# A change to a kernel

A Trainium2 kernel in raw Bass. Each change is traced through the code before it is run; then its result is given, and at the end why.

## The inputs

From the reference program:

~~~python
D_MODEL = 1024
BATCH = 1
SEQ = 512
DEPTH = 2
N_MIXERS = 2
PLE_DIM = 256
CONV_DIM = D_MODEL
CONV_WIDTH = 31
HEAD_DIM = 64
HEADS_PER_GROUP = 8
DILATION_GROUPS = ((128, 1), (512, 4), (2048, 16))
N_GROUPS = len(DILATION_GROUPS)
QKV_DIM = N_GROUPS * HEADS_PER_GROUP * HEAD_DIM
ATTN_OUT_DIM = HEADS_PER_GROUP * HEAD_DIM
BLOCK = 128
ROPE_THETA = 500000.0
ROT_DIM = HEAD_DIM // 4
EPS = 1e-6
NEG_INF = -1e30
N_CONV_LAYERS = (DEPTH + 1) // 2
N_ATTN_LAYERS = DEPTH // 2
OUT_SCALE = (2.0 * DEPTH) ** -0.5
PLE_SCALE = 0.5
DEPTH_2 = 1
CHUNK = 64
ATT_HEADS = 8
ATT_KV_HEADS = 2
ATT_HEAD_DIM = 64
IDX_HEADS = 8
IDX_HEAD_DIM = 64
TOPK_MAX = 256
Q_BLOCK = 128
MLSTM_HEADS = 4
MLSTM_QK_DIM = 64
MLSTM_V_DIM = 128
CONV_WIDTH_2 = 4
MIX_A = ATT_HEADS * ATT_HEAD_DIM
MIX_B = MLSTM_HEADS * MLSTM_V_DIM
D_FF = 2816
D_IN = sum(SPLIT_WIDTHS)
_drawn_inputs = setup_inputs
def setup_inputs(seed=0):
    out = dict(first_inputs(seed))
    for name, value in second_inputs(seed + 1).items():
        if name != "x":
            out[name + "_2"] = value
    return out
def setup_inputs(seed=0):
    import zlib
    import numpy as np
    out = dict(_drawn_inputs(seed))
    spreads = {}
    factors = {'norm_g': 7.191,
     'conv_dw_b': 5.406,
     'conv_ln_g': 8.0,
     'conv_ln_b': 8.0,
     'attn_q_norm': 8.0,
     'attn_k_norm': 8.0,
     'ple_norm_g': 33.731,
     'ffn1_norm_2': 5.276,
     'mix_norm_2': 3.849,
     'q_norm_2': 94.389,
     'k_norm_2': 92.637,
     'idx_k_norm_2': 112.232,
     'conv_b_2': 28.871,
     'b_i_2': 200.0,
     'b_f_2': 39.472,
     'm_head_norm_2': 64.0,
     'ffn2_norm_2': 23.702}
    for name, (base, spread) in spreads.items():
        noise = np.random.default_rng([zlib.crc32(name.encode()), seed]).standard_normal(out[name].shape)
        drawn = base * np.exp(spread * noise) if base else spread * noise
        out[name] = __import__('jax').numpy.asarray(drawn.astype(out[name].dtype))
    for name, factor in factors.items():
        out[name] = (out[name] * factor).astype(out[name].dtype)
    return out
~~~

## The kernel

This version passes the check below. Parts that the changes do not touch are left out, as marked.

~~~python
from collections import defaultdict
from contextlib import ExitStack, contextmanager
import numpy as np
import concourse.bass as bass
from concourse import mybir
P = 128
S = 512
D = 1024
KC = D // P
RING = 4
AHEAD = 3
EPS = 1e-6
NEG = -1e30
TAKEN = -3e38
CONV_W = 31
D_FF = 2816
FF = D_FF // P
HEAD = 64
# ... lines 19 to 40 left out
CONSTS = {"ones": 0, "ident": 128, "head_ones": 256, "diag_block": 384, "diag_causal": 512}
# ... lines 42 to 46 left out
FFN_TILES = [e for part, (a, b) in enumerate(SPANS) for e in
             [(m, half) for m in range(a, b) for half in range(2)] + [("down", part, m) for m in range(KC)]]
FFN_NO = {e: n for n, e in enumerate(FFN_TILES)}
JOINS = FF - PLAIN
QUARTER = D // 2
# ... lines 52 to 59 left out
JOINED = {TILES0[stage] + FFN_NO[m, half]: JOINS * f + m - PLAIN
          for f, stage in enumerate(FFNS) for m in range(PLAIN, FF) for half in range(2)}
BARRIERS = ()
PAIR_CLEARED = 1
# ... lines 64 to 73 stand in the diff
PAD = 32
class Counts:
    def __init__(self):
        self.n, self.rate, self.i = defaultdict(int), {}, None
    def at(self, sem, off=0):
# ... lines 79 to 84 left out
    def up(self, sem, by=1):
        self.n[sem] = self.n.get(sem, 0) + by
        return self.at(sem)
    @contextmanager
    def repeat(self, eng, times, rates):
        before = dict(self.n)
# ... lines 91 to 95 left out
        made = {s: v - before.get(s, 0) for s, v in self.n.items() if v != before.get(s, 0)}
# ... lines 97 to 125 left out
WINDOW = 2 * P
QB = P // NQ
TIMES = {"chunk": 4 * len(QK_TILES), "unit": 4 * UNITS, "pair": 4 * PAIRS}
def build(nc, weights, x_in, ple_in, pos_in, params_in, consts_in, masks_in, out, spill):
    ctx = ExitStack()
    with ctx:
        def sb(name, shape, dt=F32):
            return ctx.enter_context(nc.sbuf_tensor(name, shape, dt))
        def sem(name):
            return ctx.enter_context(nc.semaphore(name))
        sb("edge", [P, LINE - LINE // 4])
        X = sb("X", [P, KC, S])
        def scope(*specs):
            with ExitStack() as s:
                return [s.enter_context(nc.sbuf_tensor(n, sh, dt)) for n, sh, dt in specs]
# ... lines 141 to 146 left out
        w_hi = sb("w_hi", [P, RING, D], F32R)
        w_lo = sb("w_lo", [P, RING, D])
# ... lines 149 to 151 left out
        tmp = sb("tmp", [P, 2, S])
# ... lines 153 to 156 left out
        ps = ctx.enter_context(nc.psum_tensor("ps", [P, 8, S], F32))
        def const(name, n=P):
            return con[:, CONSTS[name]:CONSTS[name] + n]
        def col(name, j=0, n=1):
            return par[:, PARAMS[name] + j:PARAMS[name] + j + n]
        ident = const("ident")
        ones = const("ones")
        head_ones = const("head_ones")
        with ExitStack() as s_first:
            ex, at_C, at_S = [s_first.enter_context(nc.sbuf_tensor(n, [P, S], F32)) for n in ("ex", "at_C", "at_S")]
            G_hi, G_lo, pl_P1 = scope(("G_hi", [P, KC, S], F32R), ("G_lo", [P, KC, S], F32R),
                                      ("pl_P1", [P, KC, S], F32))
# ... lines 169 to 178 stand in the diff
            (at_raw, at_pair, at_mask, at_T, at_SG, at_Sm, at_PT, at_Yh, at_Yl, at_V, at_st) = scope(
                ("at_raw", [P, 12, S], F32), ("at_pair", [P, 2, S], F32), ("at_mask", [P, 4, S], F32),
                ("at_T", [P, 2, S], F32), ("at_SG", [P, 2, S], F32),
                ("at_Sm", [P, 2, S], F32), ("at_PT", [P, 2, PT_COLUMNS], F32),
                ("at_Yh", [P, 4, S], F32R), ("at_Yl", [P, 4, S], F32R), ("at_V", [P, 6, S], F32), ("at_st", [P, 4, 4], F32))
        mid_hi, mid_lo, B_hi, B_lo, w_sum, s_hi, s_lo = scope(
# ... lines 185 to 187 left out
        _, x_first, _, x_second = scope(
            ("mid_first", [P, PLAIN, S], F32), ("x_first", [P, 4, S], F32), ("mid_second", [P, KC - 4, S], F32),
            ("x_second", [P, 4, S], F32))
        m_hi, m_lo = scope(("m_hi", [P, KC, S], F32R), ("m_lo", [P, KC, S], F32R))
        with ExitStack() as s_mix:
            def keep(n, sh, dt):
                return s_mix.enter_context(nc.sbuf_tensor(n, sh, dt))
# ... lines 195 to 199 left out
            with ExitStack() as s_ml:
                ml_U, ml_k, ml_m, ml_h, ml_EB, ml_cT = [s_ml.enter_context(nc.sbuf_tensor(n, sh, F32)) for n, sh in (
# ... lines 202 to 208 left out
        landed = [sem(f"landed{i}") for i in range(RING)]
# ... lines 210 to 215 left out
        lo_landed = [sem(f"lo_landed{i}") for i in range(RING)]
        tile_done = sem("tile_done")
        read_out = sem("read_out")
        ended = {e: sem(f"ended_{e}") for e in ("act", "dve", "pe", "pool")}
        act_chain = sem("act_chain")
        dve_chain = sem("dve_chain")
# ... lines 222 to 234 left out
        x_new = sem("x_new")
        scaled = sem("scaled")
        var_done = sem("var_done")
# ... lines 238 to 248 stand in the diff
        y_done = sem("y_done")
        rs_done = sem("rs_done")
        tmp_done = sem("tmp_done")
# ... lines 252 to 300 left out
        def stage_end(eng, own, k, stage):
# ... lines 302 to 309 left out
            eng.drain().then_inc(ended[own], 1)
# ... lines 311 to 385 left out
        def region(m, i):
            return ps[:, 4 * (m % 2) + REGIONS.index(i), 0:HALF]
# ... lines 388 to 391 left out
                return (B_hi if high else B_lo)[:, i, :].rearrange("p (b s) -> p b s", b=4)
            return (H_hi if high else H_lo)[:, 2 * (i - 3):2 * (i - 3) + 2, :].rearrange("p a (b s) -> p (a b) s", b=2)
        def raw_operand(i):
# ... lines 395 to 407 stand in the diff
                sp.dma_start(X[:, 2 * q:2 * q + 2, :], x_in[:, 2 * q:2 * q + 2, :]).then_inc(x_loaded[q], 16)
            for u in range(RING):
                sp.dma_start(w_raw[:, u, :], weights[u]).then_inc(landed[u], 16)
# ... lines 411 to 415 left out
            for n in range(RING, n_tiles):
                sp.wait_ge(lo_landed[n % RING], 16 * (n // RING))
                if n - RING in JOINED:
                    sp.wait_ge(w_summed, JOINED[n - RING] + 1)
                sp.dma_start(w_raw[:, n % RING, :], weights[n % N_TILES]).then_inc(landed[n % RING], 16)
# ... lines 421 to 425 left out
        def _(pool):
            def low(n):
                u = n % RING
                pool.wait_ge(hi_done, n + 1)
                width = QUARTER if n in JOINED and n - 1 in JOINED and JOINED[n - 1] == JOINED[n] else D
# ... lines 431 to 458 stand in the diff
            pool.wait_ge(dve_out, PAIR_CLEARED)
            for c in range(4):
                for j in range(SLOTS):
                    if j in QK_TILES:
                        i = QK_TILES.index(j)
# ... lines 464 to 472 left out
                    low(first + SLOTS * c + j)
            for n in range(first + 4 * SLOTS, sum(TILES)):
                low(n)
        @block.scalar
        def _(act):
            k = Counts()
            k.up(x_summed)
            def link(instr):
                instr.then_inc(act_chain, 1)
                act.wait_ge(act_chain, k.up(act_chain))
            def copy(out_ap, in_ap):
                return act.activation(out_ap, in_ap, ACT.Copy)
            def prep_hi():
# ... lines 486 to 488 left out
                if n >= RING:
                    act.wait_ge(tile_done, k.at("prep", 1 - RING))
                return copy(w_hi[:, s, :], w_raw[:, s, :])
            def prep_low():
                s = k.n.get("prep", 0) % RING
                act.activation(w_lo[:, s, :].bitcast(F32R), w_raw[:, s, :], ACT.Copy, scale=-1.0).then_inc(hi_done, 1)
# ... lines 495 to 508 left out
            def guess(bank, scale, made=None, times=1):
                made = x_totalled if made is None else made
                act.wait_ge(made, k.up(made, times))
                if k.n.get(r0_done, 0):
                    act.wait_ge(rs_done, k.at(r0_done))
                act.activation(r0[:, :], ps[:, bank, :], ACT.Ln, bias=col("eps"), scale=scale).then_inc(ln_done, 1)
                act.wait_ge(ln_done, k.up(ln_done))
                act.activation(r0[:, :], r0[:, :], ACT.Exp, scale=-0.5).then_inc(r0_done, 1)
                k.up(r0_done)
            def guess_var():
                act.wait_ge(var_done, k.up(var_done))
                link(act.activation(r0[:, :], var[:, :], ACT.Ln))
                act.activation(r0[:, :], r0[:, :], ACT.Exp, scale=-0.5).then_inc(r0_done, 1)
# ... lines 522 to 530 left out
            def new_x(m, n, hi, gain, made, order=None):
                act.wait_ge(made, k.up(made))
                if hi is not None:
                    for j in range(m, m + n):
# ... lines 535 to 537 left out
                        act.activation(dst, src, ACT.Copy, scale=col(gain, j)).then_inc(split_hi, 1)
                        k.up(split_hi)
                square_x(m, n)
            def split(dst, src_slot=None, src=None):
                act.wait_ge(tmp_done, k.up(tmp_done))
                copy(dst, tmp[:, src_slot, :] if src is None else src).then_inc(split_hi, 1)
# ... lines 544 to 549 left out
            def ple(hi, gain, order=None):
# ... lines 551 to 553 left out
                for u in range(KC):
                    k.up(tile_done)
                    act.wait_ge(read_out, k.up(read_out))
                    act.activation(sq[:, u % 2, :], tmp[:, u % 2, :], ACT.Sigmoid).then_inc(gated, 1)
# ... lines 558 to 580 left out
            def ffn(f, last_adds):
# ... lines 582 to 597 left out
                def mid_high(m):
                    act.wait_ge(tmp_done, k.up(tmp_done))
                    copy(mid_hi[:, m % KC, :], tmp[:, m % 2, :]).then_inc(split_hi, 1)
                    k.up(split_hi)
                def sums_high(m):
# ... lines 603 to 606 left out
                    copy(s_hi[:, m % 2, :], quarters(w_sum, 0, 3)).then_inc(sum_hi, 1)
                def fourth_high(m):
                    u = (join_tile(f, m) + 1) % RING
                    copy(quarters(w_hi[:, u, :], 1), quarters(w_sum, 3)).then_inc(sum_hi, 1)
                def keep(m, to, of, product):
                    act.wait_ge(product_done, PRODUCTS * join_no(f, m) + product)
                    copy(half(to, m), region(m, of)).then_inc(product_kept, 1)
                def period(m):
# ... lines 615 to 626 left out
                    copy(half(rx, m), region(m, 4)).then_inc(product_kept, 1)
# ... lines 628 to 682 left out
            for j in range(2):
                act.activation(tmp[:, j, :], X[:, 6 + j, :], ACT.Square).then_inc(first_squared, 1)
            prep_hi().then_inc(first_hi, 1)
            act.wait_ge(par_loaded, 16)
            guess(7, 1.0 / D, first_totalled)
            prep_low()
            prep_hi().then_inc(first_hi, 1)
            prep_low()
            for c in range(KC):
                split(H_hi[:, c, :], c % 2)
                if c in (1, 4):
# ... lines 694 to 731 stand in the diff
                    prep()
                if c in PLE_AT:
                    m = PLE_AT.index(c)
                    act.wait_ge(ple_loaded, 32)
                    copy(pl_hi[:, m, :], pl_raw[:, m, :])
                    act.activation(pl_lo[:, m, :].bitcast(F32R), pl_raw[:, m, :], ACT.Copy, scale=-1.0)\
                        .then_inc(ple_hi, 1)
                act.wait_ge(tile_done, CONV_DONE["g", c])
                act.activation(cv_G[:, c, :], ps[:, 4, :], ACT.Silu).then_inc(gate_out, 1)
                k.up(gate_out)
            prep()
            prep()
            k.up(y_done, KC)
            stage_end(act, "act", k, 0)
            begin(k, 1)
            def projected(t):
                act.wait_ge(tile_done, k.up(tile_done) if t else TILES0[1])
                for q in range(2):
# ... lines 750 to 752 left out
                    copy(dst, src).then_inc(read_out, 1)
# ... lines 754 to 761 left out
            act.wait_ge(y_done, k.at(y_done))
# ... lines 763 to 789 left out
            def angles(u):
                if u == KC - 1:
                    act.wait_ge(angles_done, 2)
                    act.activation(at_S[:, :], at_C[:, :], ACT.Sin).then_inc(angles_used, 1)
                    act.wait_ge(angles_used, 1)
                    act.activation(at_C[:, :], rp[:, 4, :], ACT.Sin).then_inc(angles_used, 1)
# ... lines 796 to 805 left out
            def exps(a, n):
                for u in pair_units(n):
                    act.wait_ge(m_done, UNITS * a + u + 1)
                    st, probs = at_st[:, u % 4, :], unit_home(a, u)
                    act.activation(probs, probs, ACT.Exp, bias=st[:, 1:2], accum_out=st[:, 2:3]).then_inc(e_done, 1)
            def turned_out(a, n):
# ... lines 812 to 814 left out
                for u in pair_units(n):
# ... lines 816 to 821 left out
                    copy(home[:, NQ * HEAD:PT_COLUMNS], turned[:, WINDOW:S]).then_inc(pt_done, 1)
            def values_out(pair, v):
                act.wait_ge(v_turned, GROUPS * pair + v + 1)
                copy(at_V[:, 3 * (pair % 2) + v, :], ps[:, 1, :]).then_inc(v_copied, 1)
# ... lines 826 to 1075 left out
        def _(dve):
            k = Counts()
            k.up(x_summed)
            def link(instr):
                instr.then_inc(dve_chain, 1)
                dve.wait_ge(dve_chain, k.up(dve_chain))
# ... lines 1082 to 1164 left out
            def adds_to_x(parts, scale, hi, lo, gain, squared=True, between=None, moved=()):
# ... lines 1166 to 1174 left out
                for u in range(KC):
# ... lines 1176 to 1178 left out
                    first = parts and u < KC - 1
# ... lines 1180 to 1187 left out
            def ffn(f, gain, last_adds):
# ... lines 1189 to 1212 left out
                def sources(m):
                    n = join_tile(f, m)
                    first, second = w_raw[:, n % RING, :], w_raw[:, (n + 1) % RING, :]
# ... lines 1216 to 1233 left out
                def fourth_low(m):
                    u = (join_tile(f, m) + 1) % RING
                    dve.wait_ge(sum_hi, 2 * join_no(f, m) + 2)
                    dve.tensor_tensor(quarters(w_lo[:, u, :], 1).bitcast(F32R), quarters(w_sum, 3),
                                      quarters(w_hi[:, u, :], 1).bitcast(F32), ALU.subtract).then_inc(sum_lo, 1)
                def out(m, to, n, a, b):
                    dve.tensor_tensor(to[:, m % 2, HALF * n:HALF * n + HALF], a, b, ALU.add).then_inc(outs_made, 1)
# ... lines 1241 to 1313 left out
                for part, (a, b) in enumerate(SPANS):
# ... lines 1315 to 1332 left out
            for _ in range(4):
                dve.drain().then_inc(read_out, 1)
            dve.drain().then_inc(x_summed, 1)
# ... lines 1336 to 1343 stand in the diff
                dve.tensor_tensor(t[:, 0, :], t[:, 0, :], t[:, 1, :], ALU.add).then_inc(first_summed, 1)
            prep()
            prep()
            dve.wait_ge(par_loaded, 16)
            newton(7, 1.0 / D, rx, first_totalled)
# ... lines 1349 to 1390 stand in the diff
            stage_end(dve, "dve", k, 0)
# ... lines 1392 to 1398 stand in the diff
                    prep()
            prep()
            newton(7, 1.0 / D, rs, sq_used, KC)
            for c in range(KC + 2):
                if c < KC:
                    dve.scalar_tensor_tensor(tmp[:, c % 2, :], cv_Y[:, c, :], col("ln_g", c), rs[:, :], ALU.mult,
                                             ALU.mult).then_inc(tmp_done, 1)
                    k.up(tmp_done)
                if 0 <= c - 1 < KC:
                    dve.wait_ge(act_out, k.up(act_out))
                    dve.tensor_tensor(cv_Y[:, c - 1, :], sq[:, (c - 1) % 2, :], cv_G[:, c - 1, :], ALU.mult)\
                        .then_inc(tmp_done, 1)
                    k.up(tmp_done)
                if c >= 2:
                    split(H_lo[:, c - 2, :], cv_Y[:, c - 2, :], H_hi[:, c - 2, :])
# ... lines 1414 to 1463 left out
            def masked_pair(a, n):
# ... lines 1465 to 1467 left out
                for u in pair_units(n):
                    st = at_st[:, u % 4, :]
                    link(dve.tensor_tensor_reduce(
                        out=unit_home(a, u), in0=ps[:, score_bank(a, u), :], in1=at_mask[:, unit_rows(u)[1], :],
                        scale=HEAD ** -0.5, scalar=TAKEN, op0=ALU.add, op1=ALU.max, accum_out=st[:, 0:1]))
# ... lines 1473 to 1771 left out
        def _(pe):
            k = Counts()
            k.up(x_summed)
            def tile(groups, arriving=None, room=None, between=None):
                s = k.n.get("tile", 0) % RING
                k.up("tile")
                pe.wait_ge(lo_landed[s], k.up(lo_landed[s], 16))
                for bank, first, last, blocks in groups:
                    if room is not None and bank in room:
                        pe.wait_ge(read_out, room[bank])
                    for n, (b, x_hi, x_lo) in enumerate(blocks):
                        if between is not None:
                            between(n)
                        if arriving is not None:
                            pe.wait_ge(split_lo, arriving[n])
                        wh = w_hi[:, s, b * P:(b + 1) * P]
                        wl = w_lo[:, s, b * P:(b + 1) * P].bitcast(F32R)
                        for q, (w, x) in enumerate(((wh, x_hi), (wh, x_lo), (wl, x_hi))):
                            mm = pe.matmul(ps[:, bank, :], w, x, start=first and n == 0 and q == 0,
                                           stop=last and n == len(blocks) - 1 and q == 2,
                                           skip_group_check=between is not None)
                mm.then_inc(tile_done, 1)
            def two_tiles(banks, hi, lo, arriving, order, first_done=None):
# ... lines 1795 to 1797 left out
                for which, b in order:
# ... lines 1799 to 1803 left out
                    for q, (w, x) in enumerate(((wh, hi), (wh, lo), (wl, hi))):
                        mm = pe.matmul(ps[:, banks[which], :], w, x[:, b, :], start=b == 0 and q == 0,
# ... lines 1806 to 1810 left out
            def first_tiles(arriving, late):
# ... lines 1812 to 1814 left out
                for n in range(KC + late):
                    for s in range(2):
# ... lines 1817 to 1823 left out
                        if n >= late:
# ... lines 1825 to 1827 left out
                            mm = pe.matmul(ps[:, s, :], w_lo[:, s, b * P:(b + 1) * P].bitcast(F32R), H_hi[:, b, :],
# ... lines 1829 to 1833 left out
            def held_back(late, filling):
                first, second = [(0, b) for b in range(KC)], [(1, b) for b in range(KC)]
# ... lines 1836 to 1854 left out
            def norm(bank=4):
                pe.wait_ge(x_summed, k.at(x_summed))
                pe.matmul(ps[:, bank, :], ones, var[:, :], start=True, stop=True).then_inc(x_totalled, 1)
# ... lines 1858 to 1871 left out
            def ffn(f):
                stage = FFNS[f]
                def product(m, w, wl, i, of, begins):
                    for b in range(4):
                        at = slice(b * P, (b + 1) * P)
                        xh, xl = operand(True, i)[:, b, :], operand(False, i)[:, b, :]
                        for q, (a, x) in enumerate(((w[:, at], xh), (w[:, at], xl), (wl[:, at].bitcast(F32R), xh))):
                            mm = pe.matmul(region(m, of), a, x, start=begins and b == 0 and q == 0,
                                           stop=b == 3 and q == 2, skip_group_check=True)
                    return mm
                def joined(m):
                    no = join_no(f, m)
                    first, second = k.n["tile"] % RING, (k.n["tile"] + 1) % RING
# ... lines 1885 to 1897 left out
                    pe.wait_ge(lo_landed[second], second_lo)
# ... lines 1899 to 1902 left out
                    product(m, *tile_quarter(second, 0), 0, 0, True).then_inc(product_done, 1)
                    pe.wait_ge(lo_landed[first], first_lo)
                    x_operand(1)
                    bank_read(1)
                    product(m, *tile_quarter(first, 1), 1, 2, True).then_inc(product_done, 1)
# ... lines 1908 to 1910 left out
                    product(m, *sums(1), 3, 5, True).then_inc(product_done, 1)
                    pe.wait_ge(product_kept, COPIES * no + 1)
                    x_operand(4)
                    product(m, *sums(2), 4, 0, False).then_inc(product_done, 1)
                    x_operand(5)
                    bank_read(3)
                    product(m, *tile_quarter(first, 0), 5, 4, True).then_inc(tile_done, 1)
                    pe.wait_ge(product_kept, COPIES * no + 2)
                    pe.wait_ge(sum_lo, 2 * no + 2)
                    product(m, *tile_quarter(second, 1), 2, 5, False).then_inc(tile_done, 1)
                    pe.wait_ge(product_kept, COPIES * no + 3)
                    x_operand(6)
                    product(m, *sums(0), 6, 0, False).then_inc(product_done, 1)
# ... lines 1924 to 1930 left out
                made = k.n[split_lo]
                for part, (a, b) in enumerate(SPANS):
# ... lines 1933 to 1936 left out
                    for m in range(KC):
                        pe.wait_ge(read_out, adds + max(0, m - 3))
                        tile([(m % 4, True, True, blocks(mid_hi, mid_lo, n=b - a))],
                             None if m else [made + a + n + 1 for n in range(b - a)])
                k.up(split_lo, FF)
            begin(k, 0)
            def keep_running(times):
                for _ in range(times):
                    pe.matmul(ps[:, 6, 0:P], ones, ones, start=True, stop=True)
            pe.wait_ge(ones_made, 1)
            keep_running(13)
            pe.wait_ge(first_squared, 1)
# ... lines 1949 to 1955 stand in the diff
            pe.wait_ge(first_summed, 2)
            pe.matmul(ps[:, 7, :], ones, cv_acc[:, 0, :], start=False, stop=True).then_inc(first_totalled, 1)
            keep_running(24)
            def project(t, at, room):
                pe.wait_ge(read_out, room)
                tile([(at + m, True, True, blocks(pl_hi, pl_lo.bitcast(F32R), n=2, at=2 * (t // 2), first=2 * m))
# ... lines 1962 to 1968 left out
            for c in range(KC):
                if c + 1 < KC:
                    a = 2 * ((c + 1) % 2)
                    if c:
                        pe.wait_ge(read_out, READ0[0] + c)
                    tile([(a, True, True, blocks(H_hi, H_lo))])
                    tile([(a + 1, True, True, blocks(H_hi, H_lo))])
# ... lines 1976 to 2009 stand in the diff
            for c in range(KC):
                sum_squares(c, KC, 7)
            k.up(r0_done)
# ... lines 2013 to 2055 left out
            def pair_scores(a, n):
# ... lines 2057 to 2063 left out
                for g in (1, 2):
                    for b in (3, 2, 1, 0):
                        for u in pair_units(n):
                            mm = far_scores(a, u, g, b)
                mm.then_inc(s_done, 1)
            def two_values(a, first):
# ... lines 2070 to 2073 left out
                pe.wait_ge(pt_done, UNITS * a + first + 2)
                r = unit_rows(first)[1]
                for b in (4, 5, 0, 1, 2, 3):
                    for u in (first, first + 1):
# ... lines 2078 to 2080 left out
                        mm = pe.matmul(ps[rows, 6, r * P + q0:r * P + q1],
                                       at_V[:, 3 * (a % 2) + g, v * P + rows.start:v * P + rows.stop],
                                       turned_home(a, u)[:, BAND_AT[b]:BAND_AT[b] + q1 - q0], start=b == 4, stop=b == 3,
                                       skip_group_check=True)
                        if b == 3:
                            mm.then_inc(o_done, 1)
            def turn_probs(a, u):
                pe.wait_ge(p_done, UNITS * a + u + 1)
                probs = unit_home(a, u)
                for n, b in enumerate((1, 0, 2, 3)):
                    mm = pe.transpose(ps[:, turned_bank(u), n * P:(n + 1) * P], probs[:, b * P:(b + 1) * P], ident)
                mm.then_inc(t_done, 1)
# ... lines 2093 to 2097 left out
            def turn_values(c, g):
# ... lines 2099 to 2103 left out
                for b in range(NQ):
                    v = value_rows(c, g)
                    mm = pe.transpose(ps[:, 1, b * P:(b + 1) * P], v[:, b * P:(b + 1) * P], ident)
                mm.then_inc(v_turned, 1)
            def first_projection(n, pairs):
                s = (k.n["tile"] + n // 2) % RING
                for b in pairs:
                    at = (4 * (n % 2) + b) * P
                    wh, wl = w_hi[:, s, at:at + P], w_lo[:, s, at:at + P].bitcast(F32R)
                    for q, (w, x) in enumerate(((wh, at_Yh), (wh, at_Yl), (wl, at_Yh))):
                        mm = pe.matmul(ps[:, n, :], w, x[:, b, :], start=b == 0 and q == 0, stop=b == 3 and q == 2,
                                       skip_group_check=True)
                return mm
            def total():
# ... lines 2118 to 2179 left out
            for n in range(4):
                mm = first_projection(n, (3,))
# ... lines 2182 to 2279 left out
            for s_ in range(15):
# ... lines 2281 to 2290 left out
                if phase == 0 and h < MH:
# ... lines 2292 to 2296 left out
                    for n in range(2):
                        mm = pe.matmul(ps[:, 5 - n, :],
# ... lines 2299 to 2301 left out
                if phase == 1 and h < MH:
                    pe.wait_ge(max_copied, h + 1)
                    pe.wait_ge(qk_copied, MH)
                    for b in range(NQ):
                        mm = pe.matmul(flat(ps[:, 4:7, :])[:, key_block(b)], ml_k[:, h, b * P:(b + 1) * P],
                                       ml_U[0:HEAD, h, b * P:S], start=True, stop=True)
                    mm.then_inc(kq_made, 1)
                if phase == 2 and h < MH:
                    if h:
                        pe.wait_ge(h_done, h)
                    for b in range(NQ):
                        pe.wait_ge(kq_done, NQ * h + b + 1)
                        for bank, w in ((2, ml_U[:, 4 + h, b * P:(b + 1) * P]), (3, ones)):
                            mm = pe.matmul(ps[:, bank, P * b:S], w, ml_E[:, key_block(b)], start=b == 0,
                                           stop=b == NQ - 1, skip_group_check=True)
                    mm.then_inc(sums_made, 1)
                if s_ == 9:
                    pe.wait_ge(var_done, k.at(var_done))
                    pe.wait_ge(read_out, k.at(read_out, -1))
                    for b in range(NQ):
                        mm = pe.transpose(ps[:, 7, b * P:(b + 1) * P], ds_kvi[:, 2, b * P:(b + 1) * P], ident)
# ... lines 2323 to 2350 left out
            for step in range(SPARSE_PAIRS):
                both = [(u, *SPARSE_UNITS[u]) for u in (2 * step, 2 * step + 1)]
                for u, _, _, b in both:
                    pe.wait_ge(p_done, k.up(p_done))
                    for kb in range(b + 1):
                        mm = pe.transpose(ps[:, 6 + u % 2, kb * P:(kb + 1) * P],
                                          ds_P[:, u % 2, kb * P:(kb + 1) * P], ident)
                    mm.then_inc(t_done, 1)
# ... lines 2359 to 2365 left out
                for kb in range(b + 1):
                    for u, c, half, _ in both:
                        rows = slice(HEAD * half, HEAD * half + HEAD)
                        mm = pe.matmul(ps[rows, 2 + b % 2, c * P:(c + 1) * P],
                                       ds_kvi[:, 2, kb * P + rows.start:kb * P + rows.stop],
                                       ds_PT[:, u % 2, kb * P:(kb + 1) * P], start=kb == 0, stop=kb == b,
                                       skip_group_check=True)
                        if kb == b:
                            mm.then_inc(o_done, 1)
# ... lines 2375 to 2424 left out
def _arrays(x, p, positions, norm_g, conv_w_in, conv_dw, conv_dw_b, conv_ln_g, conv_ln_b, conv_w_out, attn_w_in,
# ... lines 2426 to 2431 left out
    at = [0]
# ... lines 2433 to 2451 left out
    t, first_ple = _tiles(conv_w_in[0]), wide(ple_w_proj[0])
    for kind, c in CONV_ORDER:
        if kind == "p":
# ... lines 2455 to 2461 stand in the diff
            n = KC * "asg".index(kind) + c
            put(t[n:n + 1])
    put(first_ple[1:])
# ... lines 2465 to 2473 left out
    q, kk, v, iq, ik, iw, mx, mv, mi, mf, mo, ga, gb = np.split(
        w, np.cumsum([512, 128, 128, 512, 64, 8, 512, 512, 4, 4, 512, D]), axis=1)
    small = np.zeros((D, P), f)
# ... lines 2477 to 2498 left out
    taps = np.concatenate([conv_dw[0], conv_dw_b[0][None]])
# ... lines 2500 to 2531 left out
    which, key_res, key_l = (v.reshape(1, 1, WINDOW) for v in np.meshgrid(np.arange(2), np.arange(4), np.arange(QB), indexing="ij"))
# ... lines 2533 to 2545 left out
~~~

## The check

Each version is built for the chip and then run in the instruction-level simulator with its race detector on. The run must end, and the outputs must be finite and agree with the reference within bounds. A version can fail by a data race, a semaphore race, a deadlock, NaN or inf, wrong values, a read of memory that it has not written, or a refusal by the build. The simulator fills memory that was never written with NaN and refuses most reads of bytes that still belong to an earlier tile.

## Change 1, to the kernel above

~~~diff
--- before.py
+++ after.py
@@ -64,10 +64,11 @@
 PI = 3.1415925
 ROUND = 1.5 * 2.0 ** 23
 TURN = (6.28125, 0.0019350051879882812, 3.019916e-07)
-NEAR_TAPS = 3
 PLE_AT = (2, 3, 4, 5)
-PE_TAPS = [tuple(range(2, 2 + NEAR_TAPS))] * (KC - 1) + [tuple(range(2, 2 + KC))]
-DVE_TAPS = [tuple(t for t in range(CONV_W) if t not in taps) for taps in PE_TAPS]
+POOL_TAPS = tuple(range(2, 10))
+LAST_TAPS = tuple(range(10, 14))
+DVE_TAPS = [tuple(t for t in range(CONV_W) if t not in POOL_TAPS and (c < KC - 1 or t not in LAST_TAPS))
+            for c in range(KC)]
 CONV_ORDER = [("a", 0), ("s", 0)] + [e for c in range(KC) for e in
                                      ([("a", c + 1), ("s", c + 1)] if c + 1 < KC else []) + [("g", c)]] + [("p", 0), ("d", KC - 1)]
 CONV_DONE = {e: n + 1 for n, e in enumerate(CONV_ORDER)}
@@ -169,10 +170,9 @@
             with ExitStack() as s_conv:
                 cv_Y, cv_G, pl_raw, pl_hi, pl_lo = [s_conv.enter_context(nc.sbuf_tensor(n, [P, m, S], dt)) for n, m, dt in (
                     ("cv_Y", KC, F32), ("cv_G", KC, F32), ("pl_raw", 4, F32), ("pl_hi", 4, F32R), ("pl_lo", 4, F32))]
-                cv_sg, cv_a, cv_yh, cv_yl, cv_acc, cv_dg = scope(
-                    ("cv_sg", [P, 2, S], F32), ("cv_a", [P, 2, S], F32), ("cv_yh", [P, 2, PAD + S], F32R),
-                    ("cv_yl", [P, 2, PAD + S], F32), ("cv_acc", [P, 2, S], F32),
-                    ("cv_dg", [P, 4, NEAR_TAPS * P], F32R))
+                cv_sg, cv_a, cv_yh, cv_yl, cv_acc = scope(
+                    ("cv_sg", [P, 2, S], F32), ("cv_a", [P, 2, PAD + S], F32), ("cv_yh", [P, PAD + S], F32R),
+                    ("cv_yl", [P, PAD + S], F32), ("cv_acc", [P, 2, S], F32))
                 pl_P0, pl_half = scope(("pl_P0", [P, KC, S], F32), ("pl_half", [P, 4, S], F32))
             _, _, _, rp = scope(("rp_Y", [P, KC, S], F32), ("rp_G", [P, KC, S], F32), ("rp_raw", [P, 4, S], F32),
                                 ("rp", [P, 5, S], F32))
@@ -238,11 +238,8 @@
         gate_out = sem("gate_out")
         taps_begun = sem("taps_begun")
         y_hi = sem("y_hi")
-        tap_hi = sem("tap_hi")
-        tap_low = sem("tap_low")
-        diag_made = sem("diag_made")
-        diag_out = sem("diag_out")
-        sum_landed = sem("sum_landed")
+        pool_summed = sem("pool_summed")
+        channels_added = sem("channels_added")
         ple_hi = sem("ple_hi")
         ple_lo = sem("ple_lo")
         y_lo = sem("y_lo")
@@ -395,13 +392,12 @@
             return quarter(*((0, 0), (1, 0), (1, 1), (0, 1), (1, 1), (1, 0), (0, 0))[i])
         def quarters(t, first, n=1):
             return t[:, QUARTER * first:QUARTER * (first + n)]
-        def running_sums(c):
-            return (cv_acc, tmp)[c % 2]
-        def tap_col(low, c, t):
-            at = 256 * low + 32 * c + CONV_W - 1 - t
-            return ex[:, at:at + 1]
-        def diag(c, low, n):
-            return cv_dg[:, 2 * (c % 2) + low, n * P:(n + 1) * P]
+        def sum_bank(c, n):
+            return ps[:, 5 + (2 * c + 2 + n) % 3, :]
+        def shifted(c, t):
+            return cv_a[:, c % 2, PAD - t:PAD - t + S]
+        def tap_col(c, t):
+            return col("taps", 32 * c + CONV_W - 1 - t)
         @block.sync
         def _(sp):
             for q in (2, 3):
@@ -431,28 +427,42 @@
                 pool.dma_start(w_lo[:, u, 0:width], w_raw[:, u, 0:width], accum_op=ALU.add).then_inc(lo_landed[u], 16)
             pool.dma_start(con[:, P:NCONST], consts_in[:, P:NCONST]).then_inc(con_loaded, 16)
             first = TILES0[4] + AHEAD + 1
-            def y_low(c):
-                pool.wait_ge(y_hi, c + 1)
-                pool.dma_start(cv_yl[:, c % 2, PAD:PAD + S], cv_a[:, c % 2, :], accum_op=ALU.add).then_inc(y_lo, 16)
+            def y_low():
+                pool.wait_ge(y_hi, 1)
+                pool.dma_start(cv_yl[:, PAD:PAD + S], shifted(KC - 1, 0), accum_op=ALU.add).then_inc(y_lo, 16)
+            def pool_taps(c, a, b):
+                for t in POOL_TAPS[a:b]:
+                    if t == POOL_TAPS[1]:
+                        pool.wait_ge(taps_begun, 2 * c + 2)
+                    else:
+                        pool.wait_ge(pool_summed, (len(POOL_TAPS) - 1) * c + POOL_TAPS.index(t) - 1)
+                    acc = cv_acc[:, c % 2, :]
+                    pool.scalar_tensor_tensor(acc, shifted(c, t), tap_col(c, t), acc, ALU.mult, ALU.add)\
+                        .then_inc(pool_summed, 1)
             def channel_sum(c):
                 pool.wait_ge(y_done, c + 1)
-                if c == 0:
-                    pool.dma_start(at_C[:, :], cv_Y[:, c, :]).then_inc(sum_landed, 16)
-                else:
-                    pool.wait_ge(sum_landed, 16 * c)
-                    pool.dma_start(at_C[:, :], cv_Y[:, c, :], accum_op=ALU.add).then_inc(sum_landed, 16)
+                if c > 1:
+                    pool.wait_ge(channels_added, c - 1)
+                pool.tensor_tensor(at_C[:, :], cv_Y[:, 0, :] if c == 1 else at_C[:, :], cv_Y[:, c, :], ALU.add)\
+                    .then_inc(channels_added, 1)
             def ple_low(m):
                 pool.wait_ge(ple_hi, m + 1)
                 pool.dma_start(pl_lo[:, m, :], pl_raw[:, m, :], accum_op=ALU.add).then_inc(ple_lo, 16)
             for n in range(RING):
                 low(n)
             for c in range(KC):
-                y_low(c)
-                for n in range(3 if c < KC - 1 else 2):
-                    low(RING + 3 * c + n)
+                if c == KC - 1:
+                    y_low()
+                pool_taps(c, 1, 4)
+                low(RING + 3 * c)
+                pool_taps(c, 4, 6)
+                low(RING + 3 * c + 1)
+                pool_taps(c, 6, 8)
+                if c < KC - 1:
+                    low(RING + 3 * c + 2)
                 if c in PLE_AT:
                     ple_low(PLE_AT.index(c))
-                if c:
+                if c > 1:
                     channel_sum(c - 1)
             for n in range(RING + 3 * KC - 1, first):
                 low(n)
@@ -694,38 +704,25 @@
                     prep_hi()
                 if c in (2, 5):
                     prep_low()
-            copy(ex[:, 0:256].bitcast(F32R), col("taps", 0, 256)).then_inc(tap_hi, 1)
-            act.wait_ge(tap_hi, 1)
-            act.wait_ge(tap_low, 1)
             def conv_gate(c):
                 act.wait_ge(tile_done, CONV_DONE["s", c])
                 act.activation(cv_sg[:, c % 2, :], ps[:, 2 * (c % 2) + 1, :], ACT.Sigmoid).then_inc(gated, 1)
                 k.up(gated)
-            def make_diag(c):
-                if c >= 2:
-                    act.wait_ge(diag_out, c - 1)
-                for n, t in enumerate(PE_TAPS[c]):
-                    for low in range(2):
-                        last = act.activation(diag(c, low, n), ident, ACT.Copy, scale=tap_col(low, c, t))
-                last.then_inc(diag_made, 1)
             act.preload_act_table_set("sigmoid_and_others")
             conv_gate(0)
             for c in range(KC):
                 act.wait_ge(read_out, k.up(read_out))
                 if c >= 2:
                     act.wait_ge(y_done, c - 1)
-                acc = running_sums(c)
-                for n, t in enumerate(DVE_TAPS[c][0:2]):
-                    act.activation(acc[:, n, t:S], cv_a[:, c % 2, 0:S - t], ACT.Copy if n else ACT.Identity,
-                                   bias=0.0 if n else col("taps", 32 * c + CONV_W),
-                                   scale=col("taps", 32 * c + CONV_W - 1 - t)).then_inc(taps_begun, 1)
-                copy(cv_yh[:, c % 2, PAD:PAD + S], cv_a[:, c % 2, :])
-                act.activation(cv_yl[:, c % 2, PAD:PAD + S].bitcast(F32R), cv_a[:, c % 2, :], ACT.Copy, scale=-1.0)\
-                    .then_inc(y_hi, 1)
-                k.up(y_hi)
+                act.activation(sum_bank(c, 0), shifted(c, 0), ACT.Identity, bias=col("taps", 32 * c + CONV_W),
+                               scale=tap_col(c, 0)).then_inc(taps_begun, 1)
+                act.activation(cv_acc[:, c % 2, :], shifted(c, POOL_TAPS[0]), ACT.Copy,
+                               scale=tap_col(c, POOL_TAPS[0])).then_inc(taps_begun, 1)
+                if c == KC - 1:
+                    copy(cv_yh[:, PAD:PAD + S], shifted(c, 0))
+                    act.activation(cv_yl[:, PAD:PAD + S].bitcast(F32R), shifted(c, 0), ACT.Copy, scale=-1.0)\
+                        .then_inc(y_hi, 1)
                 prep()
-                if c < KC - 1:
-                    make_diag(c)
                 prep()
                 if c < KC - 1:
                     conv_gate(c + 1)
@@ -1336,8 +1333,9 @@
             begin(k, 0)
             dve.memset(ones, 1.0).then_inc(ones_made, 1)
             for y in (cv_yh, cv_yl):
-                dve.memset(y[:, :, 0:PAD].bitcast(F32), 0.0)
-            for q, t in ((0, cv_a), (1, cv_acc)):
+                dve.memset(y[:, 0:PAD].bitcast(F32), 0.0)
+            dve.memset(cv_a[:, :, 0:PAD], 0.0)
+            for q, t in ((0, cv_a[:, :, PAD:PAD + S]), (1, cv_acc)):
                 dve.wait_ge(x_loaded[q], 16)
                 x = X[:, 2 * q:2 * q + 2, :]
                 link(dve.tensor_tensor(t[:, :, :], x, x, ALU.mult))
@@ -1349,42 +1347,39 @@
             normed("norm_g0")
             prep()
             prep()
-            dve.wait_ge(tap_hi, 1)
-            dve.tensor_tensor(ex[:, 256:512], col("taps", 0, 256), ex[:, 0:256], ALU.subtract).then_inc(tap_low, 1)
-            def add_sums(c):
-                acc = running_sums(c)
+            def join(c):
+                total = tmp[:, c % 2, :]
                 dve.wait_ge(dve_chain, k.at(dve_chain))
-                link(dve.tensor_tensor(acc[:, 0, 1:S], acc[:, 0, 1:S], acc[:, 1, 1:S], ALU.add))
-            def add_diag(c):
+                dve.wait_ge(pool_summed, (len(POOL_TAPS) - 1) * (c + 1))
+                link(dve.tensor_tensor(total, sum_bank(c, 0), cv_acc[:, c % 2, :], ALU.add))
                 if c < KC - 1:
-                    dve.wait_ge(diag_out, c + 1)
+                    dve.tensor_tensor(cv_Y[:, c, :], sum_bank(c, 1), total, ALU.add).then_inc(y_done, 1)
                 else:
+                    link(dve.tensor_tensor(total, sum_bank(c, 1), total, ALU.add))
                     dve.wait_ge(tile_done, CONV_DONE["d", c])
-                dve.tensor_tensor(cv_Y[:, c, :], running_sums(c)[:, 0, :], ps[:, 5, :], ALU.add).then_inc(y_done, 1)
+                    dve.tensor_tensor(cv_Y[:, c, :], ps[:, 5, :], total, ALU.add).then_inc(y_done, 1)
                 k.up(y_done)
             for c in range(KC):
                 dve.wait_ge(gated, k.up(gated))
-                a = cv_a[:, c % 2, :]
-                if c >= 2:
-                    dve.wait_ge(y_lo, 16 * (c - 1))
-                dve.tensor_tensor(a, ps[:, 2 * (c % 2), :], cv_sg[:, c % 2, :], ALU.mult).then_inc(read_out, 1)
+                dve.tensor_tensor(shifted(c, 0), ps[:, 2 * (c % 2), :], cv_sg[:, c % 2, :], ALU.mult)\
+                    .then_inc(read_out, 1)
                 dve.wait_ge(read_out, k.up(read_out))
-                k.up(y_hi)
                 if c:
-                    add_sums(c - 1)
-                    add_diag(c - 1)
-                for n, t in enumerate(DVE_TAPS[c]):
-                    if n < 2:
-                        dve.wait_ge(taps_begun, 2 * c + n + 1)
-                        continue
-                    w = col("taps", 32 * c + CONV_W - 1 - t)
-                    acc = running_sums(c)[:, n % 2, t:S]
-                    if n > 3:
+                    join(c - 1)
+                first, second, *others = DVE_TAPS[c]
+                dve.tensor_scalar(sum_bank(c, 1), shifted(c, second), tap_col(c, second), None, ALU.mult)\
+                    .then_inc(dve_chain, 1)
+                k.up(dve_chain)
+                for n, t in enumerate(others):
+                    acc = sum_bank(c, n % 2)[:, t:S]
+                    if n == 0:
+                        dve.wait_ge(taps_begun, 2 * c + 1)
+                    else:
                         dve.wait_ge(dve_chain, k.at(dve_chain, -1))
-                    dve.scalar_tensor_tensor(acc, a[:, 0:S - t], w, acc, ALU.mult, ALU.add).then_inc(dve_chain, 1)
+                    dve.scalar_tensor_tensor(acc, cv_a[:, c % 2, PAD:PAD + S - t], tap_col(c, t), acc, ALU.mult, ALU.add)\
+                        .then_inc(dve_chain, 1)
                     k.up(dve_chain)
-            add_sums(KC - 1)
-            add_diag(KC - 1)
+            join(KC - 1)
             for _ in range(RING + 3 * KC - 1 - k.n["prep"]):
                 prep()
             k.up(gate_out, KC)
@@ -1392,7 +1387,7 @@
             begin(k, 1)
             dve.wait_ge(pe_out, k.up(pe_out))
             for c in range(KC):
-                dve.scalar_tensor_tensor(cv_Y[:, c, :], ps[:, 6, :], -1.0 / D, cv_Y[:, c, :], ALU.mult, ALU.add)\
+                dve.scalar_tensor_tensor(cv_Y[:, c, :], ps[:, 4, :], -1.0 / D, cv_Y[:, c, :], ALU.mult, ALU.add)\
                     .then_inc(n_done, 1)
                 k.up(n_done)
                 if c in (3, 6):
@@ -1949,7 +1944,7 @@
             for j in range(2):
                 pe.matmul(ps[:, 7, :], ones, sq[:, j, :], start=j == 0, stop=False)
             pe.wait_ge(first_summed, 1)
-            pe.matmul(ps[:, 7, :], ones, cv_a[:, 0, :], start=False, stop=False)
+            pe.matmul(ps[:, 7, :], ones, cv_a[:, 0, PAD:PAD + S], start=False, stop=False)
             for j in range(2):
                 pe.wait_ge(first_squared, 2 + j)
                 pe.matmul(ps[:, 7, :], ones, tmp[:, j, :], start=False, stop=False)
@@ -1976,34 +1971,24 @@
                 if c:
                     pe.wait_ge(gate_out, c)
                 tile([(4, True, True, blocks(H_hi, H_lo))])
-                if c:
-                    pe.wait_ge(y_done, c)
-                if c < KC - 1:
-                    pe.wait_ge(y_lo, 16 * (c + 1))
-                shifted = [[y[:, c % 2, PAD - t:PAD - t + S] for y in (cv_yh, cv_yl.bitcast(F32R))] for t in PE_TAPS[c]]
                 if c == KC - 1:
                     pe.wait_ge(ple_lo, 64)
                     project(0, 0, READ0[0] + KC)
-                    pe.wait_ge(y_lo, 16 * (c + 1))
-                    tile([(5, True, True, [(n, yh, yl) for n, (yh, yl) in enumerate(shifted)])])
-                else:
-                    pe.wait_ge(diag_made, c + 1)
-                    for n, (yh, yl) in enumerate(shifted):
-                        for q, (low, y) in enumerate(((0, yh), (0, yl), (1, yh))):
-                            mm = pe.matmul(ps[:, 5, :], diag(c, low, n), y, start=n == 0 and q == 0,
-                                           stop=n == NEAR_TAPS - 1 and q == 2)
-                    mm.then_inc(diag_out, 1)
+                    pe.wait_ge(y_done, c)
+                    pe.wait_ge(y_lo, 16)
+                    tile([(5, True, True, [(n, cv_yh[:, PAD - t:PAD - t + S], cv_yl.bitcast(F32R)[:, PAD - t:PAD - t + S])
+                                           for n, t in enumerate(LAST_TAPS)])])
                 k.up(read_out)
             k.up(gate_out, KC)
-            for s_ in (y_hi, y_done):
-                k.up(s_, KC)
+            k.up(y_done, KC)
             stage_end(pe, "pe", k, 0)
             begin(k, 1)
             k.up(read_out, 2)
-            pe.wait_ge(sum_landed, 16 * (KC - 1))
-            pe.matmul(ps[:, 6, :], ones, at_C[:, :], start=True, stop=False, skip_group_check=True)
+            pe.wait_ge(channels_added, KC - 2)
+            pe.wait_ge(gate_out, KC)
+            pe.matmul(ps[:, 4, :], ones, at_C[:, :], start=True, stop=False, skip_group_check=True)
             pe.wait_ge(y_done, k.at(y_done))
-            pe.matmul(ps[:, 6, :], ones, cv_Y[:, KC - 1, :], start=False, stop=True,
+            pe.matmul(ps[:, 4, :], ones, cv_Y[:, KC - 1, :], start=False, stop=True,
                       skip_group_check=True).then_inc(pe_out, 1)
             k.up(pe_out)
             k.up(n_done, KC)
@@ -2455,7 +2440,7 @@
             put(first_ple[0:1])
         elif kind == "d":
             diag = np.zeros((1, P, KC, P), f)
-            for n, tap in enumerate(PE_TAPS[c]):
+            for n, tap in enumerate(LAST_TAPS):
                 diag[0, np.arange(P), n, np.arange(P)] = conv_dw[0][CONV_W - 1 - tap, P * c:P * (c + 1)]
             put(diag)
         else:
~~~

### Trace

1. Hunks in order.
- Tables: `POOL_TAPS` is 2..9, `LAST_TAPS` 10..13, `DVE_TAPS` the remainder.
- Scope: `cv_a` gains PAD; `cv_yh`/`cv_yl` become single; `cv_dg` goes; `cv_acc` moves.
- Semaphores: five leave, `pool_summed` and `channels_added` arrive.
- Helpers: `sum_bank` (PSUM banks 5..7), `shifted`, `tap_col`.
- Pool: seven taps per channel on `cv_acc`; channel sums into `at_C` by `tensor_tensor`.
- ACT: starts one PSUM sum and `cv_acc`; splits y only for c=7; no diagonals.
- DVE: pad memset, taps in PSUM, `join`.
- DVE stage 1: mean read from bank 4.
- PE: padded square operand; tile "d" only; mean in bank 4.
- `_arrays`: diagonals from `LAST_TAPS`.

2. Tap cover. For c<7, DVE has 0, 1, 10..30 (23 taps), and ACT starts tap 0 while DVE starts tap 1 itself. Tap 2 is ACT's write of `cv_acc`, and Pool adds 3..9. For c=7, 10..13 go to PE and DVE keeps 0, 1, 14..30. Each of 31 taps appears once, and the bias comes in with tap 0. `_arrays` places `CONV_W - 1 - tap` in blocks 0..3, the blocks that the tile enumerates.

3. Banks from `5 + (2 * c + 2 + n) % 3`: c=0 has 7,5; c=1 has 6,7; c=2 has 5,6; c=6 has 7,5; c=7 has 6,7. Can ACT begin channel c in a bank that DVE still uses? ACT's bank for c=2 is 5, also `sum_bank(0, 1)`, last read by the final add of `join(0)`. ACT waits `y_done, c - 1` = 1, the increment on that add. DVE's own bank for c=1 is 7, `sum_bank(0, 0)`, whose read is a `link` in `join(0)`. Tile "d" writes bank 5 for c=7 and PE waits `y_done, c` = 7, after `join(6)` has read it. No two engines meet in a bank.

4. First use of 5..7. Bank 7 carried the first norm; ACT's write follows DVE's `read_out`, which follows `newton(7...)` in DVE order and ACT's own `guess`. Bank 6 has `keep_running`, earlier in PE order than the tiles that `conv_gate(1)` needs. Calls in the left-out PE lines are not visible.

5. DVE chain. Counted within the channel, `tensor_scalar` raises the chain to 1; n=0 waits `taps_begun` at 2c+1, covering ACT's tap 0, and raises it to 2. n=1 waits for 1, the bank-1 initial write; n=2 waits for 2, its bank-0 predecessor. `join` waits for the complete chain. Every DVE instruction has at most one PSUM tensor input, within the limit of one that the Trainium skill states for VectorE.

6. Pool chain. For c=0: tap 3 waits `taps_begun` 2, tap 4 waits `pool_summed` 1, tap 9 waits 6; `join(0)` waits 7. For c=3: tap 4 waits 22, and `join(3)` waits 28. For c=7: tap 9 waits 55, and `join(7)` waits 56. All operands are in SBUF, so GpSimd's ban on PSUM is kept. Whether `scalar_tensor_tensor` has a Pool form the Trainium skill does not say.

7. Buffer reuse. `cv_a[c % 2]` is rewritten by DVE at c=2 after `join(0)` at c=1, which needed Pool's seven taps; Pool's first needed both ACT reads. `cv_acc[0]` is rewritten by ACT after `y_done` 1. Pads are zeroed by an early DVE memset; later DVE `read_out` increments order it for ACT and Pool. `tmp[:, c % 2]` is a DVE accumulator two channels apart.

8. Could Pool's new order block weights? Before iteration c it has issued `low` through 3c+3, and tile ("s", c) is index 3c, so `conv_gate(c)` can finish. `channel_sum(c - 1)` waits `y_done` c, needing only earlier Pool taps and gate c. At c=7 it issues 25 (tile "d") and 26; the loop resumes at 27. No cycle appears.

9. Channel sum. `channel_sum` runs for 1..6, with six increments, and PE waits `KC - 2` = 6. Channel 1 adds rows 0 and 1, and row 7 enters by the second matmul. Bank 4 is free after `gate_out` 8, and DVE reads it after `pe_out`.

10. Overlays. `scope` closes its tensors before returning, so the following `pl_P0`, `pl_half` occupy the same bytes. Assuming sequential placement, the new offsets are: `cv_sg` 0..4096, `cv_a` ..8448, `cv_yh` ..10624, `cv_yl` ..12800, `cv_acc` ..16896. `pl_P0` is 0..16384 and `pl_half` 16384..24576. So `cv_acc[:, 1, 384:512]`, bytes 16384..16896, now lies under the start of `pl_half`. Before, c=7 summed in `tmp`, and the bytes under `pl_half` were the end of `cv_yl`, `cv_acc` (last used for c=6) and `cv_dg`. All of these were finished by tile "d".

11. Who orders the first write of `pl_half`? In stage 1, ACT's `projected(0)` waits only `TILES0[1]`, apparently tile "d", then copies banks out. Its destination (lines 750 to 752) is left out. `pl_half`, four slots, fits the first projection's four blocks, and its place above `pl_P0` avoids the `cv_a` that DVE may still be reading. `BARRIERS = ()` suggests no meeting at the stage end.

12. Does tile "d" follow the last use of `cv_acc[1]`? PE waits `y_done` 7 (channel 6), `y_lo` 16 and the weights. `low(25)` follows only three Pool taps of channel 7. Four Pool taps, the remaining DVE taps and `join(7)`'s read of `cv_acc[:, 1, :]` may still be ahead. Hence ACT's copy to bytes 16384..16896 would have no order against Pool's writes and DVE's read. The line that could close it, `act.wait_ge(y_done, k.at(y_done))`, is printed after the definition of `projected`; whether `projected(0)` is called before it lies in lines 754 to 761.

13. Forecast. Taps, banks, counts and Pool's order hold as printed. The one exposed place is the 512-byte overlap of `cv_acc[1]` with `pl_half`: a race if the first projection is copied before that `y_done` wait, as the separate buffer suggests. The expected first failure is a data race between ACT's copy and the channel-7 sum; if the wait precedes the copy, the version should pass.

Verdict before the run: it fails with a data race (chance of passing: 50 in 100).

### Result

The version was refused by the build.

~~~text
ValueError: I-733: Engine Pool is invalid for TensorScalarPtr instruction. Must be DVE. A scalar_tensor_tensor runs only on the Vector engine (DVE), and the compiler refuses the program. Use nc.vector.scalar_tensor_tensor
  line 2407, in kernel: build(nc, *args, out, spill)
  line 421, in build: @block.gpsimd
  line 456, in _: pool_taps(c, 1, 4)
  line 440, in pool_taps: pool.scalar_tensor_tensor(acc, shifted(c, t), tap_col(c, t), acc, ALU.mult, ALU.add)\
~~~

## Trying a fix

The message refuses `pool.scalar_tensor_tensor` in `pool_taps`, reached by the first call `pool_taps(c, 1, 4)`: its TensorScalarPtr form belongs to DVE. Step 6 left that open. The change moved taps 3..9 to Pool in this form. A repair must multiply elsewhere and leave Pool a `tensor_tensor` add. A Pool `tensor_scalar` might meet the same refusal, so ACT makes the products with the scaled `Copy` that it already uses for tap 2. Five 2048-byte slots take the scope from 16896 to 27136 bytes, its size before the change. Product g reuses a slot after `pool_summed` reaches g - 4; the last needs two adds of its channel, before that channel's `low` calls. ACT waits for `y_done` 8 at stage end, which covers the overlap of steps 10 to 12.

~~~diff
--- before.py
+++ after.py
@@ -68,4 +68,5 @@
 POOL_TAPS = tuple(range(2, 10))
 LAST_TAPS = tuple(range(10, 14))
+TAP_ROOM = 5
 DVE_TAPS = [tuple(t for t in range(CONV_W) if t not in POOL_TAPS and (c < KC - 1 or t not in LAST_TAPS))
             for c in range(KC)]
@@ -171,7 +172,7 @@
                 cv_Y, cv_G, pl_raw, pl_hi, pl_lo = [s_conv.enter_context(nc.sbuf_tensor(n, [P, m, S], dt)) for n, m, dt in (
                     ("cv_Y", KC, F32), ("cv_G", KC, F32), ("pl_raw", 4, F32), ("pl_hi", 4, F32R), ("pl_lo", 4, F32))]
-                cv_sg, cv_a, cv_yh, cv_yl, cv_acc = scope(
+                cv_sg, cv_a, cv_yh, cv_yl, cv_acc, cv_tp = scope(
                     ("cv_sg", [P, 2, S], F32), ("cv_a", [P, 2, PAD + S], F32), ("cv_yh", [P, PAD + S], F32R),
-                    ("cv_yl", [P, PAD + S], F32), ("cv_acc", [P, 2, S], F32))
+                    ("cv_yl", [P, PAD + S], F32), ("cv_acc", [P, 2, S], F32), ("cv_tp", [P, TAP_ROOM, S], F32))
                 pl_P0, pl_half = scope(("pl_P0", [P, KC, S], F32), ("pl_half", [P, 4, S], F32))
             _, _, _, rp = scope(("rp_Y", [P, KC, S], F32), ("rp_G", [P, KC, S], F32), ("rp_raw", [P, 4, S], F32),
@@ -240,4 +241,5 @@
         y_hi = sem("y_hi")
         pool_summed = sem("pool_summed")
+        taps_made = sem("taps_made")
         channels_added = sem("channels_added")
         ple_hi = sem("ple_hi")
@@ -433,11 +435,12 @@
             def pool_taps(c, a, b):
                 for t in POOL_TAPS[a:b]:
+                    g = (len(POOL_TAPS) - 1) * c + POOL_TAPS.index(t) - 1
                     if t == POOL_TAPS[1]:
                         pool.wait_ge(taps_begun, 2 * c + 2)
-                    else:
-                        pool.wait_ge(pool_summed, (len(POOL_TAPS) - 1) * c + POOL_TAPS.index(t) - 1)
+                    if g:
+                        pool.wait_ge(pool_summed, g)
+                    pool.wait_ge(taps_made, g + 1)
                     acc = cv_acc[:, c % 2, :]
-                    pool.scalar_tensor_tensor(acc, shifted(c, t), tap_col(c, t), acc, ALU.mult, ALU.add)\
-                        .then_inc(pool_summed, 1)
+                    pool.tensor_tensor(acc, acc, cv_tp[:, g % TAP_ROOM, :], ALU.add).then_inc(pool_summed, 1)
             def channel_sum(c):
                 pool.wait_ge(y_done, c + 1)
@@ -723,4 +726,10 @@
                     act.activation(cv_yl[:, PAD:PAD + S].bitcast(F32R), shifted(c, 0), ACT.Copy, scale=-1.0)\
                         .then_inc(y_hi, 1)
+                for i in range(1, len(POOL_TAPS)):
+                    g = (len(POOL_TAPS) - 1) * c + i - 1
+                    if g >= TAP_ROOM:
+                        act.wait_ge(pool_summed, g - TAP_ROOM + 1)
+                    act.activation(cv_tp[:, g % TAP_ROOM, :], shifted(c, POOL_TAPS[i]), ACT.Copy,
+                                   scale=tap_col(c, POOL_TAPS[i])).then_inc(taps_made, 1)
                 prep()
                 prep()
@@ -740,4 +749,5 @@
             prep()
             k.up(y_done, KC)
+            act.wait_ge(y_done, KC)
             stage_end(act, "act", k, 0)
             begin(k, 1)
~~~

Pool keeps only adds on SBUF operands, which removes the refused form. `y_hi` is raised before the channel-7 products wait on Pool, so `y_low` cannot close a cycle, and `join` still counts seven adds per channel. The wait for `y_done` orders the reused bytes. Remaining risks are another build rule, a left-out user of banks 5 to 7, or a count in a left-out line; the change has never run, so these weigh considerably. Chance of passing: 66 in 100.

The patched version passed the check.

The run confirms that the build accepts Pool's `tensor_tensor` adds and that the patched version passes; it was not run on a chip. The patch cures the fault. It gives up Pool's multiplication, which moves to ACT. "A repair must multiply elsewhere" said more than the message shows: it refuses one instruction on Pool. The stage-end `act.wait_ge(y_done, KC)` also keeps ACT from starting stage 1 before channel 7's sum is done. That wait guesses at the left-out copy destination, was not tested alone and is not proven necessary.

## Why change 1 failed

The rule comes from the message: an instruction must exist on the engine that issues it, whatever memories its operands lie in. SBUF operands satisfy GpSimd's ban on PSUM, but that is a separate condition. Before the change, these taps were split between TensorE's diagonal matmuls and `dve.scalar_tensor_tensor`, and the printed Pool block held only waits and `dma_start`, so the fused form was not met there.

On a chip. The build refuses this version, so no program exists and nothing reaches a chip.

The trace in hindsight. Step 6 went wrong. It reached the deciding line, left open whether `scalar_tensor_tensor` has a Pool form, and dropped the question; step 13 then named the overlap of `cv_acc[1]` with `pl_half` as "The one exposed place" and expected a data race as the first failure; both are false. The legality of the instruction on its engine was never weighed, although a build refusal is met before any race. The printed code gave a warning: every printed `scalar_tensor_tensor` of the kernel before the change is on `dve`, so the call was new to Pool.

The race of steps 10 to 13 is not shown by any result. The failing version was refused before it could run, and the patched version puts `act.wait_ge(y_done, KC)` ahead of ACT's stage 1, so its pass does not tell whether that order was needed. The copy's destination is left out.

The recounted `pool_summed` and bank numbers agree. One tile number does not: step 8 gives tile ("s", c) index 3c, but ("s", 0) is index 1 in `CONV_ORDER`. It is still within the first four `low` calls, so nothing changes.

To carry over. When a change moves arithmetic to another engine, check that the exact instruction exists on that engine, apart from whether its operands' memories are allowed; here the fused `scalar_tensor_tensor` is refused on Pool, while a scaled `Copy` on ACT and a `tensor_tensor` add on Pool build. An open legality question should outrank a possible race, since the build comes first.
